# A change to a kernel

A Trainium2 kernel in raw Bass. Each change is traced through the code before it is run; then its result is given, and at the end why.

## The inputs

From the reference program:

~~~python
D_MODEL = 1024
BATCH = 1
SEQ = 512
DEPTH = 1
DEC_BATCH = 8
DEC_SEQ = 4
PAST_LEN = 1024
PAGE_SIZE = 128
HEAD_DIM = 64
FOX_HEADS = 8
DSW_HEADS = 8
FOX_W = FOX_HEADS * HEAD_DIM
DSW_W = DSW_HEADS * HEAD_DIM
DSW_WINDOWS = (128, 512, 2048)
DSW_DILATIONS = (1, 4, 16)
DSW_TAPS = DSW_WINDOWS[0] // DSW_DILATIONS[0] + 1
DSW_MAX_WINDOW = max(DSW_WINDOWS)
FFN_HIDDEN = ((8 * D_MODEL + 3 * 256 - 1) // (3 * 256)) * 256
Q_BLOCK = 128
ROPE_THETA = 10000.0
RMS_EPS = 1e-6
SCALE = HEAD_DIM ** -0.5
FORGET_BIAS_BASE = 2.0
IN_SIZES = (FOX_W, FOX_W, FOX_W, FOX_HEADS, DSW_W, DSW_W, DSW_W, D_MODEL, D_MODEL)
IN_COLS = sum(IN_SIZES)
kernel_name = "fox_dilated_window_hybrid_step"
_drawn_inputs = setup_inputs
def setup_inputs(seed: int = 0) -> dict:
    key = jax.random.key(seed)
    ks = iter(jax.random.split(key, 32))
    f32 = jnp.float32
    def nrm(shape, scale=1.0):
        return scale * jax.random.normal(next(ks), shape, f32)
    n_pages = PAST_LEN // PAGE_SIZE
    n_phys = (5 * DEC_BATCH * n_pages + 3) // 4
    win = min(DSW_MAX_WINDOW, PAST_LEN)
    inp = {}
    inp["x_prompt"] = nrm((BATCH, SEQ, D_MODEL))
    inp["x_sample"] = nrm((DEC_BATCH, DEC_SEQ, D_MODEL))
    inp["cache_k_fox"] = nrm((DEPTH, n_phys, PAGE_SIZE, FOX_HEADS, HEAD_DIM))
    inp["cache_v_fox"] = nrm((DEPTH, n_phys, PAGE_SIZE, FOX_HEADS, HEAD_DIM))
    inp["cache_logf_fox"] = jax.nn.log_sigmoid(
        FORGET_BIAS_BASE + 2.0 * jax.random.uniform(next(ks), (DEPTH, n_phys, PAGE_SIZE, FOX_HEADS), f32)
        + nrm((DEPTH, n_phys, PAGE_SIZE, FOX_HEADS), 0.5))
    inp["state_k_dsw"] = nrm((DEPTH, DEC_BATCH, win, DSW_HEADS, HEAD_DIM))
    inp["state_v_dsw"] = nrm((DEPTH, DEC_BATCH, win, DSW_HEADS, HEAD_DIM))
    inp["page_table"] = jax.random.permutation(next(ks), n_phys)[:DEC_BATCH * n_pages].reshape(
        DEC_BATCH, n_pages).astype(jnp.int32)
    inp["norm1_g"] = 1.0 + nrm((DEPTH, D_MODEL), 0.02)
    inp["w_in"] = nrm((DEPTH, D_MODEL, IN_COLS), D_MODEL ** -0.5)
    inp["b_f"] = FORGET_BIAS_BASE + 2.0 * jax.random.uniform(next(ks), (DEPTH, FOX_HEADS), f32)
    inp["q_norm_fox"] = 1.0 + nrm((DEPTH, HEAD_DIM), 0.02)
    inp["k_norm_fox"] = 1.0 + nrm((DEPTH, HEAD_DIM), 0.02)
    inp["q_norm_dsw"] = 1.0 + nrm((DEPTH, HEAD_DIM), 0.02)
    inp["k_norm_dsw"] = 1.0 + nrm((DEPTH, HEAD_DIM), 0.02)
    inp["w_o_fox"] = nrm((DEPTH, FOX_W, D_MODEL), FOX_W ** -0.5)
    inp["w_o_dsw"] = nrm((DEPTH, DSW_W, D_MODEL), DSW_W ** -0.5)
    inp["w_out"] = nrm((DEPTH, D_MODEL, D_MODEL), D_MODEL ** -0.5)
    inp["norm2_g"] = 1.0 + nrm((DEPTH, D_MODEL), 0.02)
    inp["w_gate"] = nrm((DEPTH, D_MODEL, FFN_HIDDEN), D_MODEL ** -0.5)
    inp["w_up"] = nrm((DEPTH, D_MODEL, FFN_HIDDEN), D_MODEL ** -0.5)
    inp["w_down"] = nrm((DEPTH, FFN_HIDDEN, D_MODEL), FFN_HIDDEN ** -0.5)
    return inp
def setup_inputs(seed=0):
    import zlib
    import numpy as np
    out = dict(_drawn_inputs(seed))
    spreads = {}
    factors = {'cache_logf_fox': 3.939,
     'norm1_g': 2.825,
     'q_norm_fox': 8.0,
     'k_norm_fox': 2.821,
     'q_norm_dsw': 8.0,
     'k_norm_dsw': 3.01,
     'norm2_g': 3.91}
    for name, (base, spread) in spreads.items():
        noise = np.random.default_rng([zlib.crc32(name.encode()), seed]).standard_normal(out[name].shape)
        drawn = base * np.exp(spread * noise) if base else spread * noise
        out[name] = __import__('jax').numpy.asarray(drawn.astype(out[name].dtype))
    for name, factor in factors.items():
        out[name] = (out[name] * factor).astype(out[name].dtype)
    return out
~~~

## The kernel

This version passes the check below. Parts that the changes do not touch are left out, as marked.

~~~python
import concourse.bass as bass
from concourse import mybir
from contextlib import ExitStack
D, TP, DB, DS = 1024, 512, 8, 4
TS = DB * DS
T = TP + TS
HALF = T // 2
KT = D // 128
HD, H = 64, 8
W = H * HD
NPAIR = W // 128
FFN, KF = 2816, 22
PAST, PAGE = 1024, 128
NPG = PAST // PAGE
EPS = 1e-6
NEG = -1e30
PT_ = [128, 128, 128, 128, TS]
FOX, DSW = 0, 1
NCH = [NPG + 1, 6]
NALL = NCH[0] + NCH[1]
NKR = 5
KD = KF // 2
PASSES = ((0, 0), (0, 1), (1, 0))
COL_F, COL_G = 3 * W, 3 * W + H + 3 * W
BLOCKS = [W, 0, 3 * W + H + W, 3 * W + H, 2 * W, 3 * W + H + 2 * W]
C_ID, C_MEAN, C_ONE, C_TRI, C_NTRI, C_LC, C_COS, C_SIN, C_DM, C_FM = 0, 128, 256, 384, 512, 1408, 1920, 2240, 2560, 2584
C_END = 2588
def program(nc, x_prompt, x_sample, cache_k, cache_v, cache_lf, state_k, state_v, page_table, norm1_g, w_in, b_f,
# ... lines 29 to 31 left out
    ALU, ACT, AX = mybir.AluOpType, mybir.ActivationFunctionType, mybir.AxisListType
    ds = bass.ds
    ctx = ExitStack()
    with ctx:
        ctx.enter_context(nc.allow_non_contiguous_dma(reason="small parameter vectors"))
        names = set()
        def sem(name):
            return ctx.enter_context(nc.semaphore(name))
        ARENA = 53184
# ... lines 41 to 43 left out
        def shaped(v, shape):
            if len(shape) == 1:
                return v
            nm = "abcdef"[:len(shape)]
            return v.rearrange(f"p ({' '.join(nm)}) -> p {' '.join(nm)}", **{a: s for a, s in zip(nm, shape)})
        def put(shape, at=None, part=128):
            n = 1
            for s in shape:
                n *= s
            if at is None:
                at = cur[0]
                cur[0] += n + -n % 8
            assert at + n <= ARENA, (at, n)
            count[0] += 1
            return shaped(nc.alloc_sbuf_tensor_at(f"buffer{count[0]}", [part, n], f32, offset=arena_at + 4 * at)[:, :], shape)
        def put_r(name, shape, at):
            n = 1
            for s in shape:
                n *= s
            assert at + n <= ARENA, (at, n)
            t = nc.alloc_sbuf_tensor_at(name, [128, n], mybir.dt.float32r, offset=arena_at + 4 * at)
            return shaped(t[:, :], shape)
        cp = put([C_END + 4])
        ident = cp[:, C_ID:C_ID + 128]
        mean1 = cp[:, C_MEAN:C_MEAN + 128]
        ones = cp[:, C_ONE:C_ONE + 128]
        tri = cp[:, C_TRI:C_TRI + 128]
        ntri = cp[:, C_NTRI:C_NTRI + 896]
# ... lines 72 to 76 left out
        SEL = cur[0]
        sel = put([H, 128], part=8)
        onr = put([W], SEL)
# ... lines 80 to 102 left out
        Z = cur[0]
        WQ = put([2, 4, W], Z)
# ... lines 105 to 116 left out
        PP = put([2, TP], Z + 20480)
        PTs = put([2, TP], Z + 21504)
        Arow = put([2, 128], Z + 27648)
        AT = put([2, NPAIR, T], Z + 27904)
        WR = put([4, 1024], Z)
        WS = put_r("w_split", [2, 2, 1024], Z + 4096)
# ... lines 123 to 126 left out
        lfp = put([NCH[0], H], Z + 27136)
        cneg = put([NCH[0], H], Z + 27208)
        mp = put([128], Z + 27280)
        mcol = put([1], Z + 27408)
        dg = put([64], Z + 27416)
        ps_ = put([64], Z + 27480)
        ri = put([1], Z + 27544)
        KTs = put([3, W], Z + 32256)
        S1 = put([NALL, 32], Z + 33792)
# ... lines 136 to 143 left out
        WSD = put_r("wd_split", [2, 2, KD * 128], Z)
        yT = put([2, T], X2at)
        yst = put([2, 5, 128], X2at + 1088)
        bank = [ctx.enter_context(nc.psum_tensor(f"bank{i}", [128, 512], f32)) for i in range(8)]
        TB = (0, 1, 3)
# ... lines 149 to 185 left out
        vf_in, l_in, vd_in = [sem(s) for s in ("vfox_in", "lfox_in", "vdsw_in")]
        k_in = [sem(f"keys_in{s}") for s in range(NKR)]
        w_in_ = [sem(f"w_in{s}") for s in range(4)]
        wh_ok, wl_ok, prod_ps, g_ok = sem("w_hi"), sem("w_lo"), sem("product_halves"), sem("gate_copied")
        cc_ps, cc_ok = sem("sc_in_psum"), sem("sc_ready")
        kt_ps, kt_a, kt_v, ktq = sem("skT_psum"), sem("skT_act"), sem("skT_dve"), sem("skT_used")
        sc_ps, s1_ok, mp_ok, mt_ps, m_col, dg_ok, mb_ps, sub_ok, sp_ok, sum_ok, so_ps, ri_ok, on_ok, ot_ps, sat_ok = [sem("sa_" + n) for n in (
            "scores", "biased", "chunk_max", "max_T", "max", "max_diag", "max_bc", "shifted", "probs", "sums", "outputs", "recip", "rows", "rows_T", "outT")]
# ... lines 194 to 201 left out
        N_CONST = 10
        block = ctx.enter_context(nc.Block())
        @block.sync
        def _(sp):
# ... lines 206 to 216 left out
            def shift(b):
                sp.dma_start(kds_v[b, 0:PAST - DS], sk_v[b, DS:PAST]).then_inc(cpy, 16)
                sp.dma_start(vds_v[b, 0:PAST - DS], sv_v[b, DS:PAST]).then_inc(cpy, 16)
            for n in range(12):
                blk, kh = n // 2, n % 2
# ... lines 222 to 229 left out
            def pages(b, e, first):
                page = [sp.value_load(ptab[0:1, ds(b * NPG + n, 1)], min_val=0, max_val=n_phys - 1) for n in range(NPG)]
                if not first:
                    sp.wait_ge(cc_ps, b)
                sp.dma_start(lfp[0:DS, NPG, :], lfs_v[ds(b, 1)].rearrange("a g n -> (a g) n")).then_inc(l_in, 16)
                for n in range(NPG):
                    sp.dma_start(lfp[:, n, :], cl_v[ds(page[n], 1)].rearrange("a g n -> (a g) n")).then_inc(l_in, 16)
                for s in range(2):
                    if not first or b:
# ... lines 239 to 241 left out
                for ch in range(NALL):
                    if not (first and ch < NKR):
                        sp.wait_ge(kt_ps, b * NALL + ch - NKR + 1)
                    dst, inc = Kr[:, ch % NKR, :], k_in[ch % NKR]
                    if ch < NPG:
                        sp.dma_start(dst, ck_v[ds(page[ch], 1)].rearrange("a g n -> (a g) n")).then_inc(inc, 16)
                    elif ch == NPG:
                        sp.dma_start(dst[0:DS], kfs_v[ds(b, 1)].rearrange("a g n -> (a g) n")).then_inc(inc, 16)
                    elif ch < NALL - 2:
                        n = ch - NCH[0]
                        sp.dma_start(dst, sk_v[ds(b, 1), 512 + 128 * n:640 + 128 * n].rearrange("a g n -> (a g) n")).then_inc(inc, 16)
                    elif ch == NALL - 2:
                        sp.dma_start(Vd[:, 0, :], sv_v[ds(b, 1), 512:640].rearrange("a g n -> (a g) n")).then_inc(vd_in, 16)
                        sp.dma_start(dst, sk_v[ds(b, 1), 0:512].rearrange("a (g r) n -> (a g) r n", r=16)[:, 0:4, :]).then_inc(inc, 16)
                    else:
                        sp.dma_start(dst[0:DS], kds_v[ds(b, 1), PAST - DS:PAST].rearrange("a g n -> (a g) n")).then_inc(inc, 16)
                    if ch == NKR - 1:
                        if not first:
                            sp.wait_ge(so_ps, b)
                        for n in range(NPG):
                            sp.dma_start(Vf[:, n, :], cv_v[ds(page[n], 1)].rearrange("a g n -> (a g) n")).then_inc(vf_in, 16)
                        sp.dma_start(Vf[0:DS, NPG, :], vfs_v[ds(b, 1)].rearrange("a g n -> (a g) n")).then_inc(vf_in, 16)
                for n in range(1, 4):
                    sp.dma_start(Vd[:, n, :], sv_v[ds(b, 1), 512 + 128 * n:640 + 128 * n].rearrange("a g n -> (a g) n")).then_inc(vd_in, 16)
                sp.dma_start(Vd[:, 4, :], sv_v[ds(b, 1), 0:512].rearrange("a (g r) n -> (a g) r n", r=16)[:, 0:4, :]).then_inc(vd_in, 16)
                sp.dma_start(Vd[0:DS, 5, :], vds_v[ds(b, 1), PAST - DS:PAST].rearrange("a g n -> (a g) n")).then_inc(vd_in, 16)
            pages(0, 0, True)
            pages(1, 1, False)
# ... lines 270 to 280 left out
            with sp.Fori(0, KF // 2) as i:
                for s in range(4):
                    sp.wait_ge(wl_ok, 32 + 4 * i + s - 3)
                    sp.dma_start(ring(s), wg_v[s % 2][:, :, ds((2 * i + s // 2) * 128, 128)]).then_inc(w_in_[s], 32)
            sp.wait_ge(sat_ok, 4 * DB)
            for b in range(5, DB):
                shift(b)
            for n in range(16):
# ... lines 289 to 291 left out
                sp.dma_start(WDr[:, kh], wd_v[:, KD * kh:KD * kh + KD, m * 128:(m + 1) * 128]).then_inc(wd_in[kh], 16)
            sp.wait_ge(cpy, 16 * 2 * DB)
            sp.wait_ge(st_k, 16 * 4)
            sp.wait_ge(st_lf, 16)
# ... lines 296 to 338 left out
        def _(act):
            def squares(ok, used, inn, src, dst):
                for k in range(KT):
                    act.wait_ge(inn, k + 1)
                    if k >= 2:
                        act.wait_ge(used, k - 1)
                    nc.scalar.activation(dst[:, k % 2], src[:, k], ACT.Square).then_inc(ok, 1)
            def stds(used, ok, dst):
                act.wait_ge(used, KT)
                for hf in range(2):
                    nc.scalar.activation(dst[:, hf * HALF:(hf + 1) * HALF], bank[6 + hf][:, 0:HALF], ACT.Sqrt, bias=epsc).then_inc(ok, 1)
            def hi(dst, src, whole, n, done):
                act.wait_ge(whole, n)
                nc.scalar.copy(dst, src).then_inc(done, 1)
            def wq_hi(n):
                act.wait_ge(wq_in[n % 2], 16 * (n // 2) + 16)
                if n >= 2:
                    act.wait_ge(z_ps, 5 * (n - 1))
                nc.scalar.copy(WQs[:, n % 2, 0], WQ[:, n % 2]).then_inc(wqh_ok, 1)
# ... lines 358 to 370 left out
            def rows_block(blk):
                wq_hi(2 * blk + 2)
                for t in range(5):
                    P = PT_[t]
# ... lines 375 to 386 left out
            for k in range(2):
                if k == 0:
                    wq_hi(10)
                for t in range(5):
                    P = PT_[t]
# ... lines 392 to 407 left out
            for h in range(H):
                act.wait_ge(cb_ps, h + 1)
                nc.scalar.copy(negc[:, h], bank[6 + h % 2][:, :]).then_inc(cb_sb, 1)
            def outT(p, i):
                n = 4 * p + i
                act.wait_ge(at_ps, n + 1)
                nc.scalar.copy(AT[:, p // 4, p % 4, i * 128:(i + 1) * 128],
                               bank[6 + i % 2][:, 0:128]).then_inc(at_ok, 1)
            def step(p, u, first=False, last=False):
                if not last:
                    i = u // 2
                    N = 128 * (i + 1)
# ... lines 420 to 422 left out
                if (u - 1) % 2 == 0 and not (first and u < 1):
                    N = 128 * ((u - 1) // 2 + 1)
                    act.wait_ge(pt_ps, 8 * p + u)
                    nc.scalar.copy(PTs[:, 0, 0:N], bank[2][:, 0:N]).then_inc(pt_a, 1)
                if (u - 4) % 2 == 1 and not (first and u < 5):
                    v = (u - 4) % 8
# ... lines 429 to 432 left out
            for u in (1, 3):
                outT(7, (u + 4) // 2)
            def w_hi(c, s, first=False):
                act.wait_ge(w_in_[s], 32 * (c // 4) + 32 if isinstance(c, int) else 8 * (c - s) + 32)
                if not first:
                    act.wait_ge(prod_ps, 2 * c - 2)
                nc.scalar.copy(WS[:, s % 2, 0], WR[:, s]).then_inc(wh_ok, 1)
            def gate(b, s, hf):
                act.wait_ge(prod_ps, 4 * b + 2 * s + hf + 1)
                act.wait_ge(c_in, 16)
                nc.scalar.copy(zg[:, ds(2 * b + s, 1), hf * HALF:(hf + 1) * HALF].rearrange("p a n -> p (a n)"),
                               bank[6 + hf][:, 0:HALF]).then_inc(g_ok, 1)
            act.wait_ge(z_init, 8)
            w_hi(0, 0, True)
            w_hi(1, 1, True)
            with act.Fori(0, DB // 2) as i:
                for e in range(2):
                    b = 2 * i + e
                    for ch in range(0, NALL, 2):
                        act.wait_ge(kt_ps, b * NALL + ch + 1)
                        nc.scalar.copy(KTs[:, ch % 3], bank[TB[ch % 3]][:, :]).then_inc(kt_a, 1)
                    gate(b, 0, 0)
                    gate(b, 0, 1)
                    w_hi(4 * i + 2 * e + 2, (2 * e + 2) % 4)
                    gate(b, 1, 0)
                    act.wait_ge(sub_ok, 2 * b + 2)
                    nc.scalar.activation(S1, S1, ACT.Exp).then_inc(sp_ok, 1)
                    gate(b, 1, 1)
                    w_hi(4 * i + 2 * e + 3, (2 * e + 3) % 4)
            for k in range(2 * NPAIR):
                hi(Ahl[:, 0, k], AT[:, k // NPAIR, k % NPAIR], sat_ok, 4 * DB, ah_ok)
            for m in range(8):
                if m == 0:
                    act.wait_ge(g_ok, 4 * DB)
                nc.scalar.activation(zg[:, m:m + 9:8, :], zg[:, m:m + 9:8, :], ACT.Sigmoid).then_inc(sg_ok, 1)
            for m in range(8):
# ... lines 469 to 480 left out
            def d_hi(n):
                s = n % 2
                act.wait_ge(wd_in[s], 16 * (n // 2) + 16)
                if n >= 2:
                    act.wait_ge(d_ps, n - 1)
                else:
                    act.wait_ge(prod_ps, 2 * 76)
                nc.scalar.copy(WSD[:, s, 0], WDr[:, s].rearrange("p k n -> p (k n)")).then_inc(dh_ok, 1)
            def silu(m, s, last=False):
                c = 32 + 2 * m
                act.wait_ge(prod_ps, 2 * c + 2)
                for hf in range(2):
                    nc.scalar.activation(sg[:, s, hf * HALF:(hf + 1) * HALF], bank[4 * s + hf][:, 0:HALF], ACT.Sigmoid).then_inc(sil_ok, 1)
                if not last:
                    w_hi(c + 2, (2 * s + 2) % 4)
                act.wait_ge(ht_ok, m + 1)
                act.wait_ge(c_in, 16)
                nc.scalar.copy(Hhl[:, 0, ds(m, 1)].rearrange("p a n -> p (a n)"), tmpH).then_inc(hh_ok, 1)
                if not last:
                    w_hi(c + 3, (2 * s + 3) % 4)
# ... lines 501 to 507 left out
            def yrows(m, s, warm):
                act.wait_ge(yt_ps, m + 1)
                if warm:
                    act.wait_ge(y_st[s], 32 * (m // 2) if isinstance(m, int) else 0)
                nc.scalar.copy(yst[:, s, 0:4, :], bank[4 + 2 * s][:, :].rearrange("p (t n) -> p t n", n=128))
                nc.scalar.copy(yst[0:TS, s, 4, :], bank[5 + 2 * s][0:TS, 0:128]).then_inc(yst_ok, 1)
                act.wait_ge(yst_ok, m + 1)
                act.dma_start(yp_v[:, :, ds(m * 128, 128)], yst[:, s, 0:4, :]).then_inc(y_st[s], 16)
                act.dma_start(ys_v[:, ds(m * 128, 128)], yst[0:TS, s, 4, :]).then_inc(y_st[s], 16)
# ... lines 517 to 526 left out
        def _(dve):
            V = nc.vector
# ... lines 529 to 532 left out
            def lo(dst, whole, part, done_hi, n, done):
                dve.wait_ge(done_hi, n)
                V.tensor_tensor(dst, whole, part.bitcast(f32), ALU.subtract).then_inc(done, 1)
            def scaled(std, rok, ok, g, src, sdt, tmp, whole_ok, hi_ok):
                dve.wait_ge(std, 2)
                V.reciprocal(sdt, sdt).then_inc(rok, 1)
                dve.wait_ge(rok, 1)
                for k in range(KT + 1):
                    if k < KT:
                        if k >= 2:
                            dve.wait_ge(ok, k - 1)
                        V.scalar_tensor_tensor(tmp[:, k % 2], src[:, k], g[:, k:k + 1], sdt, ALU.mult, ALU.mult).then_inc(whole_ok, 1)
                    if k >= 1:
                        lo(X2[:, 1, k - 1], tmp[:, (k - 1) % 2], X2[:, 0, k - 1], hi_ok, k, ok)
# ... lines 547 to 565 left out
            def norm_block(blk, rope, i0):
                wq_lo(2 * blk + 2)
                for t in range(5):
                    P = PT_[t]
# ... lines 570 to 576 left out
                for t in range(5):
                    P = PT_[t]
# ... lines 579 to 614 left out
            def step(p, u, kind, first=False, last=False):
                if not last:
                    i, j, e = u // 2, u % 2, u % 4
                    N = 128 * (i + 1)
# ... lines 619 to 644 left out
                if (u - 1) % 2 == 1 and not (first and u < 1):
                    v = (u - 1) % 8
                    N = 128 * (v // 2 + 1)
# ... lines 648 to 664 left out
            part = [slice(0, NCH[0]), slice(NCH[0], NALL)]
            def own(k, j):
                at = 32 * k + DS * j
                return bank[3][64 * j:64 * j + 64, :].rearrange("p (c x) -> p c x", x=128)[:, :, at:at + DS]
            def w_lo(c, s):
                dve.wait_ge(wh_ok, c + 1)
                V.tensor_tensor(WS[:, s % 2, 1], WR[:, s], WS[:, s % 2, 0].bitcast(f32), ALU.subtract).then_inc(wl_ok, 1)
            dve.wait_ge(z_init, 8)
            w_lo(0, 0)
            w_lo(1, 1)
            def batch(b, e):
                dve.wait_ge(cc_ps, b + 1)
                V.tensor_copy(cneg, bank[5][:, 0:72].rearrange("p (c h) -> p c h", h=H)).then_inc(cc_ok, 1)
                for ch in range(1, NALL, 2):
                    dve.wait_ge(kt_ps, b * NALL + ch + 1)
                    V.tensor_copy(KTs[:, ch % 3], bank[TB[ch % 3]][:, :]).then_inc(kt_v, 1)
                dve.wait_ge(cc_ok, b + 1)
                dve.wait_ge(sc_ps, b + 1)
                sc = hq(bank[2][:, 0:NALL * 32].rearrange("p (c n) -> p c n", n=32))
                V.tensor_tensor(hq(S1)[:, part[0]], sc[:, part[0]], cneg.rearrange("p c (h e) -> p c h e", e=1).to_broadcast([128, NCH[0], H, DS]), ALU.add).then_inc(s1_ok, 1)
                V.tensor_tensor(hq(S1)[:, part[1]], sc[:, part[1]], dmask.rearrange("p c (e q) -> p c e q", e=1).to_broadcast([128, NCH[1], H, DS]), ALU.add).then_inc(s1_ok, 1)
                dve.wait_ge(s1_ok, 3 * b + 1)
                V.tensor_tensor(hq(S1)[:, NPG], hq(S1)[:, NPG], fmask.rearrange("p (a q) -> p a q", a=1).to_broadcast([128, H, DS]), ALU.add).then_inc(s1_ok, 1)
                dve.wait_ge(s1_ok, 3 * b + 3)
                for k in range(2):
                    V.reduce_max(mp[:, 32 * k:32 * k + 32], S1[:, part[k]].rearrange("p c n -> p n c"), AX.X).then_inc(mp_ok, 1)
                w_lo(2 * b + 2, (2 * e + 2) % 4)
                dve.wait_ge(mt_ps, b + 1)
                V.reduce_max(mcol[0:64], bank[5][0:64, 0:128], AX.X).then_inc(m_col, 1)
                dve.wait_ge(m_col, b + 1)
                V.tensor_scalar(dg[0:64], ident[0:64, 0:64], mcol[0:64], None, ALU.mult).then_inc(dg_ok, 1)
                dve.wait_ge(mb_ps, b + 1)
                for k in range(2):
                    V.tensor_tensor(S1[:, part[k]], S1[:, part[k]], bank[5][:, 32 * k:32 * k + 32].rearrange("p (a n) -> p a n", a=1).to_broadcast([128, NCH[k], 32]), ALU.subtract).then_inc(sub_ok, 1)
                dve.wait_ge(sp_ok, b + 1)
                for k in range(2):
                    V.reduce_sum(ps_[:, 32 * k:32 * k + 32], S1[:, part[k]].rearrange("p c n -> p n c"), AX.X).then_inc(sum_ok, 1)
                w_lo(2 * b + 3, (2 * e + 3) % 4)
                dve.wait_ge(so_ps, b + 1)
                V.reciprocal(ri[0:64], bank[5][0:64, 0:1]).then_inc(ri_ok, 1)
                dve.wait_ge(ri_ok, b + 1)
                V.tensor_scalar(onr[0:64], bank[4][0:64, :], ri[0:64], None, ALU.mult).then_inc(on_ok, 1)
                dve.wait_ge(ot_ps, b + 1)
                for k in range(2):
                    for j in range(2):
                        V.tensor_copy(AT[64 * j:64 * j + 64, k, :, ds(TP + b * DS, DS)], own(k, j)).then_inc(sat_ok, 1)
            with dve.Fori(0, DB // 2) as i:
                for e in range(2):
                    batch(2 * i + e, e)
            for k in range(2 * NPAIR):
                lo(Ahl[:, 1, k], AT[:, k // NPAIR, k % NPAIR], Ahl[:, 0, k], ah_ok, k + 1, al_ok)
            for m in range(8):
                c0, b0 = 16 + m, 4 * (m % 2)
# ... lines 718 to 741 left out
            scaled(std2_ok, rstd2_ok, u_ok, g2, xT, std2, tmpM, ut_ok, uh_ok)
            def hidden(m, s, last=False):
                b0, c0 = 4 * s, 32 + 2 * m
                dve.wait_ge(sil_ok, 2 * m + 2)
# ... lines 746 to 782 left out
        def _(pe):
            mm = nc.tensor.matmul
            def halves(banks, w, src, ks, done, first=True, last=True):
                for hf in range(2):
                    for n, (a, b) in enumerate(PASSES):
                        for e, k in enumerate(ks):
                            x = mm(banks[hf][:, 0:HALF], w(a, e), src[:, b, k, hf * HALF:(hf + 1) * HALF],
                                   start=(first and n == 0 and e == 0), stop=(last and n == 2 and e == len(ks) - 1))
                    if done is not None:
                        x.then_inc(done, 1)
                return x
# ... lines 794 to 801 left out
            def mean_square(ok, used, src):
                for k in range(KT):
                    pe.wait_ge(ok, k + 1)
                    for hf in range(2):
                        i = mm(bank[6 + hf][:, 0:HALF], mean1, src[:, k % 2, hf * HALF:(hf + 1) * HALF], start=(k == 0), stop=(k == KT - 1))
                    i.then_inc(used, 1)
# ... lines 808 to 816 left out
            def qkv(blk, first):
                for kh in range(2):
                    pe.wait_ge(wql_ok, 2 * blk + kh + 1)
                    for t in range(5):
                        if not first and kh == 0:
                            pe.wait_ge(z_used, 5 * blk + t - 4)
                        for n, (a, b) in enumerate(PASSES):
                            for k in range(4):
                                x = mm(bank[t][:, :], X2[:, a, 4 * kh + k, tile[t]], WQs[:, kh, b, k, :],
                                       start=(kh == 0 and n == 0 and k == 0), stop=(kh == 1 and n == 2 and k == 3))
                        x.then_inc(z_ps, 1)
# ... lines 828 to 854 left out
            def step(p, u, first=False, last=False):
                if not last:
                    i, j = u // 2, u % 2
                    N = 128 * (i + 1)
# ... lines 859 to 861 left out
                    mm(bank[u % 2][:, 0:N], qkT[64 * j:64 * j + 64, 8 + p, i * 128:(i + 1) * 128], qkT[64 * j:64 * j + 64, p, 0:N],
                       start=True, stop=True).then_inc(s_ps, 1)
                if not (first and u < 1) and not (last and u > 0):
                    v = (u - 1) % 8
                    n = 8 * p + u - 1
                    pe.wait_ge(p_ok, n + 1)
                    if not (first and u < 3):
                        e = (8 * p + u - 1 - v % 2) // 2
                        pe.wait_ge(pt_v if v % 2 else pt_a, e)
                    for c in range(v // 2 + 1):
                        x = nc.tensor.transpose(bank[2 + v % 2][:, c * 128:(c + 1) * 128], PP[:, v % 2, c * 128:(c + 1) * 128], ident)
                    x.then_inc(pt_ps, 1)
                if not (first and u < 2):
                    v = (u - 2) % 8
                    n = 8 * p + u - 2
                    e = (8 * p + u - 2 - v % 2) // 2
                    pe.wait_ge(pt_v if v % 2 else pt_a, e + 1)
                    if not (first and u < 4):
                        pe.wait_ge(a_ok, n - 1)
# ... lines 881 to 884 left out
                if (u - 3) % 2 == 1 and not (first and u < 4):
                    block_out(p if u >= 4 else p - 1, ((u - 3) % 8) // 2, first)
            def block_out(p, i, first=False):
                pe.wait_ge(a_ok, 8 * p + 2 * i + 2)
                if not (first and i < 2):
                    pe.wait_ge(at_ok, 4 * p + i - 1)
                nc.tensor.transpose(bank[6 + i % 2][:, 0:128], Arow[:, i % 2, :], ident).then_inc(at_ps, 1)
            for p in range(8):
                for u in range(8):
# ... lines 894 to 900 left out
            def keys_T(b, ch, first):
                if ch >= 3:
                    if ch % 2:
                        pe.wait_ge(kt_a, 8 * b + (ch - 3) // 2 + 1)
                    else:
                        pe.wait_ge(kt_v, 7 * b + (ch - 3) // 2 + 1)
                elif not first:
                    if ch == 2:
                        pe.wait_ge(sat_ok, 4 * b)
                    pe.wait_ge(kt_v if ch == 1 else kt_a, (8 * b - 1, 7 * b, 8 * b)[ch])
                pe.wait_ge(k_in[ch % NKR], 16 * (NALL // NKR * b + ch // NKR) + 16)
                for c in range(NPAIR):
                    x = nc.tensor.transpose(bank[TB[ch % 3]][:, c * 128:(c + 1) * 128], Kr[:, ch % NKR, c * 128:(c + 1) * 128], ident)
                x.then_inc(kt_ps, 1)
            def scores(b, ch):
                pe.wait_ge(kt_v if ch % 2 else kt_a, (7 if ch % 2 else 8) * b + ch // 2 + 1)
                k = 0 if ch < NCH[0] else 1
                for c in range(NPAIR):
                    x = mm(bank[2][:, ch * 32 + c * 8:ch * 32 + c * 8 + 8], KTs[:, ch % 3, c * 128:(c + 1) * 128],
                           Qs[:, k, ds(b, 1), c].rearrange("p a j q -> p (a j q)"), start=True, stop=True)
                return x
            def gate_wait(b, s, hf, first):
                if hf == 0:
                    pe.wait_ge(wl_ok, 2 * b + s + 1)
                if not (first and s == 0):
                    pe.wait_ge(g_ok, 4 * b + 2 * s + hf - 1)
            def gate(s, n):
                hf, p, k = n // 24, n // 8 % 3, n % 8
                a, b = PASSES[p]
                x = mm(bank[6 + hf][:, 0:HALF], WS[:, s, a, k * 128:(k + 1) * 128], X2[:, b, k, hf * HALF:(hf + 1) * HALF], start=(n % 24 == 0), stop=(n % 24 == 23))
                if n % 24 == 23:
                    x.then_inc(prod_ps, 1)
            def batch(b, first):
                pe.wait_ge(l_in, 16 * 9 * (b + 1))
                if not first:
                    pe.wait_ge(sub_ok, 2 * b)
                mm(bank[5][:, 0:72], ntri[:, 384:512], lfp.rearrange("p c h -> p (c h)"), start=True, stop=False)
                for c in range(NPG):
                    x = mm(bank[5][:, 8 * (c + 1):72].rearrange("p (c h) -> p c h", h=H), ntri[:, 768:896],
                           lfp[:, c:c + 1, :].to_broadcast([128, NPG - c, H]), start=False, stop=(c == NPG - 1))
                x.then_inc(cc_ps, 1)
                keys_T(b, 0, first)
                keys_T(b, 1, first)
                gate_wait(b, 0, 0, first)
                gate_wait(b, 0, 1, first)
                if not first:
                    pe.wait_ge(s1_ok, 3 * b - 1)
                for ch in range(NALL):
                    if ch + 2 < NALL:
                        keys_T(b, ch + 2, first)
                    for n in range(3):
                        gate(0, 3 * ch + n)
                    x = scores(b, ch)
                x.then_inc(sc_ps, 1)
                for n in range(45, 48):
                    gate(0, n)
                gate_wait(b, 1, 0, first)
                for n in range(24):
                    gate(1, n)
                pe.wait_ge(mp_ok, 2 * b + 2)
                nc.tensor.transpose(bank[5][:, 0:128], mp, ident).then_inc(mt_ps, 1)
                gate_wait(b, 1, 1, first)
                for n in range(24, 36):
                    gate(1, n)
                pe.wait_ge(dg_ok, b + 1)
                mm(bank[5][:, 0:64], ones[0:64], dg[0:64], start=True, stop=True).then_inc(mb_ps, 1)
                for n in range(36, 48):
                    gate(1, n)
                pe.wait_ge(sum_ok, 2 * b + 2)
                if not first:
                    pe.wait_ge(sat_ok, 4 * b)
                mm(bank[5][0:64, 0:1], ps_, ones[:, 0:1], start=True, stop=True)
                pe.wait_ge(vf_in, 16 * NCH[0] * (b + 1))
                pe.wait_ge(vd_in, 16 * NCH[1] * (b + 1))
                for k in range(2):
                    for ch in range(NCH[k]):
                        x = mm(bank[4][32 * k:32 * k + 32, :], S1[:, ch + k * NCH[0]], (Vf, Vd)[k][:, ch, :], start=(ch == 0), stop=(ch == NCH[k] - 1))
                x.then_inc(so_ps, 1)
                pe.wait_ge(on_ok, b + 1)
                for c in range(NPAIR):
                    x = nc.tensor.transpose(bank[3][:, c * 120:c * 120 + 128], onr[:, c * 128:(c + 1) * 128], ident)
                x.then_inc(ot_ps, 1)
            batch(0, True)
            with pe.Fori(1, DB) as b:
                batch(b, False)
            pe.wait_ge(sat_ok, 4 * DB)
            pe.wait_ge(g_ok, 4 * DB)
            pe.wait_ge(al_ok, 2 * NPAIR)
            def merged(m, s, first):
                pe.wait_ge(wl_ok, 16 + m + 1)
                if not first:
                    pe.wait_ge(tg_ok, 4 * m - 4)
                for hf in range(2):
                    for k in range(2):
                        for n, (a, b) in enumerate(PASSES):
                            for e in range(NPAIR):
                                x = mm(bank[4 * s + 2 * k + hf][:, 0:HALF], WS[:, s, a, (4 * k + e) * 128:(4 * k + e + 1) * 128],
                                       Ahl[:, b, 4 * k + e, hf * HALF:(hf + 1) * HALF], start=(n == 0 and e == 0), stop=(n == 2 and e == NPAIR - 1))
                    x.then_inc(prod_ps, 1)
# ... lines 1000 to 1006 left out
            def out_proj(m, s, first):
                pe.wait_ge(wl_ok, 24 + m + 1)
                if not first:
                    pe.wait_ge(h_ok, m - 1)
                halves(bank[2 * s:2 * s + 2], ring_w(s), X2, range(KT), prod_ps)
# ... lines 1012 to 1018 left out
            def up(m, s, first):
                if not first:
                    pe.wait_ge(ht_ok, m - 1)
                for k in range(2):
                    pe.wait_ge(wl_ok, 32 + 2 * m + k + 1)
                    halves(bank[4 * s + 2 * k:4 * s + 2 * k + 2], ring_w(k), X2, range(KT), prod_ps)
# ... lines 1025 to 1030 left out
            def y_out(m):
                pe.wait_ge(y_ok, m + 1)
                if m >= 2:
                    pe.wait_ge(yst_ok, m - 1)
                b0 = 4 + 2 * (m % 2)
                for t in range(4):
                    nc.tensor.transpose(bank[b0][:, t * 128:(t + 1) * 128], yT[:, m % 2, t * 128:(t + 1) * 128], ident)
                nc.tensor.transpose(bank[b0 + 1][0:TS, 0:128], yT[:, m % 2, TP:T], ident).then_inc(yt_ps, 1)
# ... lines 1039 to 1048 left out
_INS = ["x_prompt", "x_sample", "cache_k_fox", "cache_v_fox", "cache_logf_fox", "state_k_dsw", "state_v_dsw", "page_table",
# ... lines 1050 to 1060 left out
    def log_count(dist):
        n = ((dist >= 0) & (dist <= 128)) * 1 + ((dist >= 0) & (dist <= 512) & (dist % 4 == 0)) + ((dist >= 0) & (dist <= 2048) & (dist % 16 == 0))
        return np.where(n > 0, np.log(np.maximum(n, 1)), NEG)
# ... lines 1064 to 1073 left out
    for ch in range(6):
# ... lines 1075 to 1084 left out
def kernel(**inputs):
# ... lines 1086 to 1091 left out
    for name, a in [(n, inputs[n]) for n in _INS] + [("cpack", cpack), ("selin", selin)]:
        a = np.ascontiguousarray(a)
        arrays["in_" + name] = a
        args.append(nc.dram_tensor("in_" + name, a.shape, mybir.dt.from_np(a.dtype), kind="ExternalInput").ap())
    L = 1
    outs = [(1, TP, D), (DB, DS, D), (L, 1, TP, H, HD), (L, 1, TP, H, HD), (L, 1, TP, H), (L, 1, TP, H, HD), (L, 1, TP, H, HD),
            (L, DB, DS, H, HD), (L, DB, DS, H, HD), (L, DB, DS, H), (L, DB, PAST, H, HD), (L, DB, PAST, H, HD)]
    for i, shape in enumerate(outs):
        args.append(nc.dram_tensor(f"out_{i}", shape, mybir.dt.float32, kind="ExternalOutput").ap())
# ... lines 1101 to 1104 left out
~~~

## The check

Each version is built for the chip and then run in the instruction-level simulator with its race detector on. The run must end, and the outputs must be finite and agree with the reference within bounds. A version can fail by a data race, a semaphore race, a deadlock, NaN or inf, wrong values, a read of memory that it has not written, or a refusal by the build. The simulator fills memory that was never written with NaN and refuses most reads of bytes that still belong to an earlier tile.

## Change 1, to the kernel above

~~~diff
--- before.py
+++ after.py
@@ -251,13 +251,15 @@
                         n = ch - NCH[0]
                         sp.dma_start(dst, sk_v[ds(b, 1), 512 + 128 * n:640 + 128 * n].rearrange("a g n -> (a g) n")).then_inc(inc, 16)
                     elif ch == NALL - 2:
+                        if not first:
+                            sp.wait_ge(so_ps, 2 * b)
                         sp.dma_start(Vd[:, 0, :], sv_v[ds(b, 1), 512:640].rearrange("a g n -> (a g) n")).then_inc(vd_in, 16)
                         sp.dma_start(dst, sk_v[ds(b, 1), 0:512].rearrange("a (g r) n -> (a g) r n", r=16)[:, 0:4, :]).then_inc(inc, 16)
                     else:
                         sp.dma_start(dst[0:DS], kds_v[ds(b, 1), PAST - DS:PAST].rearrange("a g n -> (a g) n")).then_inc(inc, 16)
-                    if ch == NKR - 1:
+                    if ch == 2 * NKR - 1:
                         if not first:
-                            sp.wait_ge(so_ps, b)
+                            sp.wait_ge(so_ps, 2 * b - 1)
                         for n in range(NPG):
                             sp.dma_start(Vf[:, n, :], cv_v[ds(page[n], 1)].rearrange("a g n -> (a g) n")).then_inc(vf_in, 16)
                         sp.dma_start(Vf[0:DS, NPG, :], vfs_v[ds(b, 1)].rearrange("a g n -> (a g) n")).then_inc(vf_in, 16)
@@ -443,22 +445,38 @@
                 nc.scalar.copy(zg[:, ds(2 * b + s, 1), hf * HALF:(hf + 1) * HALF].rearrange("p a n -> p (a n)"),
                                bank[6 + hf][:, 0:HALF]).then_inc(g_ok, 1)
             act.wait_ge(z_init, 8)
+            def keysT(b, ch):
+                act.wait_ge(kt_ps, b * NALL + ch + 1)
+                nc.scalar.copy(KTs[:, ch % 3], bank[TB[ch % 3]][:, :]).then_inc(kt_a, 1)
+            def batch(b, e, first=False, last=False):
+                def keys_next(*chs):
+                    for ch in chs:
+                        if not last:
+                            keysT(b + 1, ch)
+                w_hi(2 * b + 1, 2 * e + 1, first)
+                keys_next(0)
+                gate(b, 0, 0)
+                keys_next(2)
+                act.wait_ge(sub_ok, 2 * b + 2)
+                nc.scalar.activation(S1, S1, ACT.Exp).then_inc(sp_ok, 1)
+                keys_next(4, 6, 8)
+                gate(b, 0, 1)
+                w_hi(2 * b + 2, (2 * e + 2) % 4)
+                keys_next(10)
+                gate(b, 1, 0)
+                keys_next(12, 14)
+                gate(b, 1, 1)
             w_hi(0, 0, True)
-            w_hi(1, 1, True)
-            with act.Fori(0, DB // 2) as i:
+            for ch in range(0, NALL, 2):
+                keysT(0, ch)
+            batch(0, 0, first=True)
+            batch(1, 1)
+            with act.Fori(1, DB // 2 - 1) as i:
                 for e in range(2):
-                    b = 2 * i + e
-                    for ch in range(0, NALL, 2):
-                        act.wait_ge(kt_ps, b * NALL + ch + 1)
-                        nc.scalar.copy(KTs[:, ch % 3], bank[TB[ch % 3]][:, :]).then_inc(kt_a, 1)
-                    gate(b, 0, 0)
-                    gate(b, 0, 1)
-                    w_hi(4 * i + 2 * e + 2, (2 * e + 2) % 4)
-                    gate(b, 1, 0)
-                    act.wait_ge(sub_ok, 2 * b + 2)
-                    nc.scalar.activation(S1, S1, ACT.Exp).then_inc(sp_ok, 1)
-                    gate(b, 1, 1)
-                    w_hi(4 * i + 2 * e + 3, (2 * e + 3) % 4)
+                    batch(2 * i + e, e)
+            batch(DB - 2, 0)
+            batch(DB - 1, 1, last=True)
+            w_hi(17, 1)
             for k in range(2 * NPAIR):
                 hi(Ahl[:, 0, k], AT[:, k // NPAIR, k % NPAIR], sat_ok, 4 * DB, ah_ok)
             for m in range(8):
@@ -665,19 +683,23 @@
             part = [slice(0, NCH[0]), slice(NCH[0], NALL)]
             def own(k, j):
                 at = 32 * k + DS * j
-                return bank[3][64 * j:64 * j + 64, :].rearrange("p (c x) -> p c x", x=128)[:, :, at:at + DS]
+                return bank[4][64 * j:64 * j + 64, :].rearrange("p (c x) -> p c x", x=128)[:, :, at:at + DS]
             def w_lo(c, s):
                 dve.wait_ge(wh_ok, c + 1)
                 V.tensor_tensor(WS[:, s % 2, 1], WR[:, s], WS[:, s % 2, 0].bitcast(f32), ALU.subtract).then_inc(wl_ok, 1)
             dve.wait_ge(z_init, 8)
             w_lo(0, 0)
-            w_lo(1, 1)
-            def batch(b, e):
+            def keysT(b, ch):
+                dve.wait_ge(kt_ps, b * NALL + ch + 1)
+                V.tensor_copy(KTs[:, ch % 3], bank[TB[ch % 3]][:, :]).then_inc(kt_v, 1)
+            def sums_of_logf(b):
                 dve.wait_ge(cc_ps, b + 1)
-                V.tensor_copy(cneg, bank[5][:, 0:72].rearrange("p (c h) -> p c h", h=H)).then_inc(cc_ok, 1)
-                for ch in range(1, NALL, 2):
-                    dve.wait_ge(kt_ps, b * NALL + ch + 1)
-                    V.tensor_copy(KTs[:, ch % 3], bank[TB[ch % 3]][:, :]).then_inc(kt_v, 1)
+                V.tensor_copy(cneg, bank[5][:, 128:200].rearrange("p (c h) -> p c h", h=H)).then_inc(cc_ok, 1)
+            def batch(b, e, last=False):
+                def keys_next(*chs):
+                    for ch in chs:
+                        if not last:
+                            keysT(b + 1, ch)
                 dve.wait_ge(cc_ok, b + 1)
                 dve.wait_ge(sc_ps, b + 1)
                 sc = hq(bank[2][:, 0:NALL * 32].rearrange("p (c n) -> p c n", n=32))
@@ -688,19 +710,24 @@
                 dve.wait_ge(s1_ok, 3 * b + 3)
                 for k in range(2):
                     V.reduce_max(mp[:, 32 * k:32 * k + 32], S1[:, part[k]].rearrange("p c n -> p n c"), AX.X).then_inc(mp_ok, 1)
-                w_lo(2 * b + 2, (2 * e + 2) % 4)
+                keys_next(1)
                 dve.wait_ge(mt_ps, b + 1)
+                if not last:
+                    sums_of_logf(b + 1)
                 V.reduce_max(mcol[0:64], bank[5][0:64, 0:128], AX.X).then_inc(m_col, 1)
                 dve.wait_ge(m_col, b + 1)
                 V.tensor_scalar(dg[0:64], ident[0:64, 0:64], mcol[0:64], None, ALU.mult).then_inc(dg_ok, 1)
                 dve.wait_ge(mb_ps, b + 1)
                 for k in range(2):
                     V.tensor_tensor(S1[:, part[k]], S1[:, part[k]], bank[5][:, 32 * k:32 * k + 32].rearrange("p (a n) -> p a n", a=1).to_broadcast([128, NCH[k], 32]), ALU.subtract).then_inc(sub_ok, 1)
+                keys_next(3)
                 dve.wait_ge(sp_ok, b + 1)
                 for k in range(2):
                     V.reduce_sum(ps_[:, 32 * k:32 * k + 32], S1[:, part[k]].rearrange("p c n -> p n c"), AX.X).then_inc(sum_ok, 1)
-                w_lo(2 * b + 3, (2 * e + 3) % 4)
-                dve.wait_ge(so_ps, b + 1)
+                keys_next(5)
+                w_lo(2 * b + 1, 2 * e + 1)
+                keys_next(7)
+                dve.wait_ge(so_ps, 2 * b + 2)
                 V.reciprocal(ri[0:64], bank[5][0:64, 0:1]).then_inc(ri_ok, 1)
                 dve.wait_ge(ri_ok, b + 1)
                 V.tensor_scalar(onr[0:64], bank[4][0:64, :], ri[0:64], None, ALU.mult).then_inc(on_ok, 1)
@@ -708,9 +735,20 @@
                 for k in range(2):
                     for j in range(2):
                         V.tensor_copy(AT[64 * j:64 * j + 64, k, :, ds(TP + b * DS, DS)], own(k, j)).then_inc(sat_ok, 1)
-            with dve.Fori(0, DB // 2) as i:
+                keys_next(9)
+                w_lo(2 * b + 2, (2 * e + 2) % 4)
+                keys_next(11, 13)
+            sums_of_logf(0)
+            for ch in range(1, NALL, 2):
+                keysT(0, ch)
+            batch(0, 0)
+            batch(1, 1)
+            with dve.Fori(1, DB // 2 - 1) as i:
                 for e in range(2):
                     batch(2 * i + e, e)
+            batch(DB - 2, 0)
+            batch(DB - 1, 1, last=True)
+            w_lo(17, 1)
             for k in range(2 * NPAIR):
                 lo(Ahl[:, 1, k], AT[:, k // NPAIR, k % NPAIR], Ahl[:, 0, k], ah_ok, k + 1, al_ok)
             for m in range(8):
@@ -905,8 +943,6 @@
                     else:
                         pe.wait_ge(kt_v, 7 * b + (ch - 3) // 2 + 1)
                 elif not first:
-                    if ch == 2:
-                        pe.wait_ge(sat_ok, 4 * b)
                     pe.wait_ge(kt_v if ch == 1 else kt_a, (8 * b - 1, 7 * b, 8 * b)[ch])
                 pe.wait_ge(k_in[ch % NKR], 16 * (NALL // NKR * b + ch // NKR) + 16)
                 for c in range(NPAIR):
@@ -930,59 +966,72 @@
                 x = mm(bank[6 + hf][:, 0:HALF], WS[:, s, a, k * 128:(k + 1) * 128], X2[:, b, k, hf * HALF:(hf + 1) * HALF], start=(n % 24 == 0), stop=(n % 24 == 23))
                 if n % 24 == 23:
                     x.then_inc(prod_ps, 1)
-            def batch(b, first):
+            def gates(b, n0, n1, first):
+                for n in range(n0, n1):
+                    if n % 24 == 0:
+                        gate_wait(b, n // 48, n // 24 % 2, first)
+                    gate(n // 48, n % 48)
+            def sums_of_logf(b, first=False):
                 pe.wait_ge(l_in, 16 * 9 * (b + 1))
                 if not first:
-                    pe.wait_ge(sub_ok, 2 * b)
-                mm(bank[5][:, 0:72], ntri[:, 384:512], lfp.rearrange("p c h -> p (c h)"), start=True, stop=False)
+                    pe.wait_ge(cc_ok, b)
+                mm(bank[5][:, 128:200], ntri[:, 384:512], lfp.rearrange("p c h -> p (c h)"), start=True, stop=False)
                 for c in range(NPG):
-                    x = mm(bank[5][:, 8 * (c + 1):72].rearrange("p (c h) -> p c h", h=H), ntri[:, 768:896],
+                    x = mm(bank[5][:, 128 + 8 * (c + 1):200].rearrange("p (c h) -> p c h", h=H), ntri[:, 768:896],
                            lfp[:, c:c + 1, :].to_broadcast([128, NPG - c, H]), start=False, stop=(c == NPG - 1))
                 x.then_inc(cc_ps, 1)
-                keys_T(b, 0, first)
-                keys_T(b, 1, first)
-                gate_wait(b, 0, 0, first)
-                gate_wait(b, 0, 1, first)
-                if not first:
-                    pe.wait_ge(s1_ok, 3 * b - 1)
-                for ch in range(NALL):
-                    if ch + 2 < NALL:
-                        keys_T(b, ch + 2, first)
-                    for n in range(3):
-                        gate(0, 3 * ch + n)
-                    x = scores(b, ch)
-                x.then_inc(sc_ps, 1)
-                for n in range(45, 48):
-                    gate(0, n)
-                gate_wait(b, 1, 0, first)
-                for n in range(24):
-                    gate(1, n)
-                pe.wait_ge(mp_ok, 2 * b + 2)
-                nc.tensor.transpose(bank[5][:, 0:128], mp, ident).then_inc(mt_ps, 1)
-                gate_wait(b, 1, 1, first)
-                for n in range(24, 36):
-                    gate(1, n)
-                pe.wait_ge(dg_ok, b + 1)
-                mm(bank[5][:, 0:64], ones[0:64], dg[0:64], start=True, stop=True).then_inc(mb_ps, 1)
-                for n in range(36, 48):
-                    gate(1, n)
+            def outputs(b, first):
                 pe.wait_ge(sum_ok, 2 * b + 2)
                 if not first:
                     pe.wait_ge(sat_ok, 4 * b)
                 mm(bank[5][0:64, 0:1], ps_, ones[:, 0:1], start=True, stop=True)
-                pe.wait_ge(vf_in, 16 * NCH[0] * (b + 1))
-                pe.wait_ge(vd_in, 16 * NCH[1] * (b + 1))
                 for k in range(2):
+                    pe.wait_ge((vf_in, vd_in)[k], 16 * NCH[k] * (b + 1))
                     for ch in range(NCH[k]):
                         x = mm(bank[4][32 * k:32 * k + 32, :], S1[:, ch + k * NCH[0]], (Vf, Vd)[k][:, ch, :], start=(ch == 0), stop=(ch == NCH[k] - 1))
-                x.then_inc(so_ps, 1)
-                pe.wait_ge(on_ok, b + 1)
-                for c in range(NPAIR):
-                    x = nc.tensor.transpose(bank[3][:, c * 120:c * 120 + 128], onr[:, c * 128:(c + 1) * 128], ident)
-                x.then_inc(ot_ps, 1)
-            batch(0, True)
-            with pe.Fori(1, DB) as b:
-                batch(b, False)
+                    x.then_inc(so_ps, 1)
+            def batch(b, first=False, last=False):
+                if not last:
+                    sums_of_logf(b + 1)
+                    keys_T(b + 1, 0, False)
+                    keys_T(b + 1, 1, False)
+                gates(b, 0, 16, first)
+                pe.wait_ge(mp_ok, 2 * b + 2)
+                nc.tensor.transpose(bank[5][:, 0:128], mp, ident).then_inc(mt_ps, 1)
+                gates(b, 16, 24, first)
+                pe.wait_ge(dg_ok, b + 1)
+                mm(bank[5][:, 0:64], ones[0:64], dg[0:64], start=True, stop=True).then_inc(mb_ps, 1)
+                for ch in range(NALL):
+                    if not last and ch + 2 < NALL:
+                        keys_T(b + 1, ch + 2, False)
+                    if ch < 7:
+                        gates(b, 24 + 2 * ch, 26 + 2 * ch, first)
+                    else:
+                        gates(b, 64 + 4 * (ch - 7), 68 + 4 * (ch - 7), first)
+                    if not last:
+                        x = scores(b + 1, ch)
+                    if ch == 6:
+                        outputs(b, first)
+                        gates(b, 38, 52, first)
+                        pe.wait_ge(on_ok, b + 1)
+                        for c in range(NPAIR):
+                            x = nc.tensor.transpose(bank[4][:, c * 120:c * 120 + 128], onr[:, c * 128:(c + 1) * 128], ident)
+                        x.then_inc(ot_ps, 1)
+                        gates(b, 52, 64, first)
+                if not last:
+                    x.then_inc(sc_ps, 1)
+            sums_of_logf(0, True)
+            keys_T(0, 0, True)
+            keys_T(0, 1, True)
+            for ch in range(NALL):
+                if ch + 2 < NALL:
+                    keys_T(0, ch + 2, True)
+                x = scores(0, ch)
+            x.then_inc(sc_ps, 1)
+            batch(0, first=True)
+            with pe.Fori(1, DB - 1) as b:
+                batch(b)
+            batch(DB - 1, last=True)
             pe.wait_ge(sat_ok, 4 * DB)
             pe.wait_ge(g_ok, 4 * DB)
             pe.wait_ge(al_ok, 2 * NPAIR)
~~~

### Trace

1. Hunks, in order.
 - SP: new wait `so_ps, 2 * b` before `Vd[:, 0]`. The Vf loads move from ch 4 to ch 9 with `so_ps, 2 * b - 1`.
 - ACT: the copies to KTs run a batch ahead, and `w_hi` becomes 0, then 2b+1 and 2b+2 per batch, then 17.
 - DVE: `own` reads bank 4 instead of 3. The cneg copy reads bank 5 columns 128:200, a batch ahead. Key copies and `w_lo` are reordered, and so_ps is waited at 2b+2.
 - PE, keys_T: the `sat_ok` wait at ch 2 is removed.
 - PE, batch: rewritten with key transposes and scores of b+1 inside batch b. The sums of logf go to bank 5 128:200, `so_ps` rises twice per batch, and the row transposes go to bank 4. Waits `sub_ok 2*b` and `s1_ok 3*b-1` are removed.

2. Vf and Vd refills. Outputs(b) raises so_ps to 2b+1 after the Vf group and to 2b+2 after the Vd group. For b=1, Vf waits for 1 and Vd for 2; for b=7, 13 and 14. The remaining Vd loads are issued behind the ch 13 wait. The Trainium skill's TensorE page states that matmuls complete in program order, so the increment on each group's last matmul covers its reads. PE waits for `vf_in` 144(b+1) and `vd_in` 96(b+1), and refills are issued only after those waits were met. No increments mix.

3. Does SP block keys that PE needs before outputs? Before outputs(b), PE transposes keys 0..8 of b+1. SP issues key 9 and only then waits for so_ps 2b+1, so keys 0..8 are already on their way. Key 13 follows the wait for 2b+2, and PE wants it at ch 11, after outputs at ch 6. lfp of b+1 waits for `cc_ps` b+1, which sums(b) gives a batch earlier. The weight wait in pages is left out. The printed ring rule (c-3) would ask at most 2b for pages(b+1), and wl_ok is 2b+1 when DVE enters batch b.

4. Key banks and KTs. ACT copies 0,2,..,14 (8 per batch) and DVE 1,3,..,13 (7), still in that order, so the counts in keys_T hold. For batch 1: ch 0 asks kt_a 7 (old ch 12), ch 1 asks kt_v 7 (old 13), ch 2 asks kt_a 8 (old 14). KTs slot ch%3: PE issues keys_T(ch) after scores(ch-3), and the copy waits for kt_ps b*15+ch+1. Across batches, scores(b, 14) precedes keys_T(b+1, 0). The removed sat_ok wait guarded row transposes in bank 3; these have left that bank, so nothing remains to guard.

5. Bank 2 without the s1_ok wait. Could scores(b+1, 0) write while DVE reads scores(b)? PE first passes `mp_ok, 2 * b + 2`. DVE issues those maxima after waiting s1_ok 3b+3, so all reads of bank 2 are over. For batch 0, scores(0, 0) waits for kt_a 1, which ACT gives after its attention work.

6. keys_T(0, 2) now precedes any wl_ok wait and writes bank 3, where DVE last read transposed probabilities. PE's final products in step wait for `pt_v` e+1, up to 32, so those reads are finished. Banks 6 and 7 still follow wl_ok 1, behind ACT's w_hi(0).

7. Bank 5, a collision candidate by bank and quadrant.
 - sums(b+1) at the head of batch b: DVE's last read for b-1 is the reciprocal, which precedes on_ok b, and PE waited for on_ok b before the row transposes of b-1. The previous cneg copy is covered by cc_ok b+1.
 - DVE copies cneg(b+1) only after mt_ps b+1. PE's next write to the bank is the broadcast behind dg_ok b+1, which follows that copy and the row maximum in DVE's FIFO.
 - The sum product waits for sum_ok 2b+2, behind both subtractions.
 The mt transpose into 0:128 may clear written-bits of the whole bank, but not data, and the group in 128:200 is already closed. That group starts over all 72 columns, then adds to 136:200 through 192:200, so every width matches 8(NPG-c). cneg(b) was consumed before s1_ok 3b+3, so its overwrite is ordered.

8. Bank 4. outputs(b) waits for sat_ok 4b, so the own copies of b-1 are done. DVE waits for 2b+2, so the Vd group is complete before onr is formed. The transposes wait for on_ok b+1. They span at most 360+128=488 columns; own reads at most 8c+32+4+3 into transpose c, i.e. column 63 for c=3, below 120 where the next overlaps. onr is rewritten after ot_ps.

9. S1 and ps_: DVE writes S1 of b+1 after so_ps 2b+2. The exponential waits for sub_ok, the sums for sp_ok.

10. Gate work. Ranges 0-16, 16-24, 24-38 over ch 0..6, 38-52, 52-64, then 64-96 over ch 7..14: 96 products, no gap. gate_wait fires at 0, 24, 48, 72 with g_ok 4b-1, 4b, 4b+1, 4b+2, each one bank use earlier. `w_hi` issues 0; 1,2; ..; 15,16; 17. c=13 has s=1 and asks w_in_ 128; c=16 has s=0 and asks 160. In the loop c-s is 4i or 4i+4. Reuse of WS asks prod_ps 2c-2: c=2b+1 asks 4b, c=2b+2 asks 4b+2, matching gate completions.

11. Can the three engines deadlock? A middle batch:
 - PE gate 0 needs wl_ok 2b+1 from batch b-1; mt needs DVE's maxima; prod 4b+1 releases ACT after key 0. ACT then copies key 2 from PE ch 0.
 - dg and mb lead to sub_ok, the exponential and sp_ok. DVE copies key 3 first, which PE ch 1 supplies with only ACT's key 0.
 - Keys 4, 6, 8 on ACT and 5, 7 on DVE follow ch 2..6. w_lo(2b+1) needs w_hi, first in ACT's batch. Of this batch's work on ACT and DVE, outputs need the sums only.
 - Gate 48 needs wl_ok 2b+2 and g_ok 4b+1, both given. DVE's so_ps wait follows key 7, which ch 5 gives.
 - Gate 47 releases ACT's gate(b,0,1) and w_hi(2b+2). ch 7..14 then alternate: key 9 by DVE, 10 by ACT after ch 8, gate 72 on g_ok 4b+2 already given, key 11, key 12, key 13, key 14.
 No edge points backward. Batch 7 skips the keys; w_hi(16) needs prod 30, reached at its gate 47, and w_hi(17) needs 32, at its end.

12. Loops: ACT and DVE run 0, 1, then i=1,2 (b=2..5), then 6, 7; PE runs 0, 1..6, 7. All make eight batches. `x` is always bound where used.

13. The initial scores read Qs, whose writes are left out. The kt_a wait covers ACT through the attention, and the last a_ok covers earlier DVE work; no printed line leaves the read open.

14. No fault was found. The riskiest access is the cneg copy from bank 5 beside mt and mb; waiting for mt_ps before it, and dg_ok behind it, closes that. The left-out page and weight waits keep some doubt. The forecast is a pass.

Verdict before the run: it passes the check (chance of passing: 88 in 100).

### Result

The version passed the check.

## Why change 1 passed

A near version failed with a data race:

~~~text
PsumBankConflict: PSUM bank conflict (core 0): PE WRITE(bank5) and the earlier DVE READ(bank5) both use PSUM bank 5, partitions 0-31, and nothing orders them: the earlier instruction is DVE instruction #589 and engine PE is only synchronized with DVE instructions through #588.
Prior Instruction I-3697 : DVE TensorCopy wait:S[sc_in_psum]>=2 out=[dt.float32@buffer46_98_set:[[72, 128], [1, 72]]] in=[dt.float32@bank5_set+128:[[512, 128], [1, 72]]]  update:S[sc_ready]++1
[cut]
~~~

From that version to this one:

~~~diff
--- before.py
+++ after.py
@@ -713,9 +713,9 @@
                 keys_next(1)
                 dve.wait_ge(mt_ps, b + 1)
+                if not last:
+                    sums_of_logf(b + 1)
                 V.reduce_max(mcol[0:64], bank[5][0:64, 0:128], AX.X).then_inc(m_col, 1)
                 dve.wait_ge(m_col, b + 1)
                 V.tensor_scalar(dg[0:64], ident[0:64, 0:64], mcol[0:64], None, ALU.mult).then_inc(dg_ok, 1)
-                if not last:
-                    sums_of_logf(b + 1)
                 dve.wait_ge(mb_ps, b + 1)
                 for k in range(2):
~~~

It holds because the early `cneg` copy sits ahead of an increment that PE waits for. Bank 5 now carries the forget-gate sums of b+1 in columns 128:200 while batch b uses the low columns for the maxima, the broadcast and the sums. The Trainium skill's PSUM page says two engines must be kept apart by bank and quadrant, not by address, so disjoint columns do not help.

In DVE's order, `sums_of_logf(b + 1)` follows `dve.wait_ge(mt_ps, b + 1)`, which orders it after PE's transpose. The row maximum, `m_col` and the multiplication that raises `dg_ok` follow it. PE's next write to bank 5, the product with `ones[0:64]`, stands behind `pe.wait_ge(dg_ok, b + 1)`.

In the near version the copy came after that multiplication. `dg_ok` could then rise before the copy had read the bank, and its own increment, `cc_ok`, is next waited for by PE only in a later batch. The message names this kind of pair: a PE write to bank 5 against DVE #589, a TensorCopy of `bank5_set+128` updating `sc_ready`, with PE synchronized only through #588. The PE instruction is not named; it is likely the broadcast product.

The trace in hindsight. Step 7 decided it: "PE's next write to the bank is the broadcast behind dg_ok b+1, which follows that copy", the order that the near version broke. Step 14 named the same access as the riskiest.

Step 6 holds where it says "Banks 6 and 7 still follow wl_ok 1, behind ACT's w_hi(0)", with one link unsaid: `gate_wait` waits for `wl_ok` 1, which `w_lo(0, 0)` raises on DVE after waiting for the `wh_ok` that `w_hi(0, 0, True)` raises on ACT.

Steps 3 and 13 rested on left-out lines: the weight wait in `pages`, and the writes of `Qs`. The pass settles both doubts for the simulator; it shows nothing of the chip.

To carry over. When a read is moved early into a PSUM bank that another engine keeps writing at other columns, check that it stands ahead of the increment which releases that engine's next write to the bank, since order is needed by bank and quadrant.
